# A change to a kernel

A Trainium2 kernel in raw Bass. Each change is traced through the code before it is run; then its result is given, and at the end why.

## The inputs

From the reference program:

~~~python
D_MODEL = 1024
BATCH = 1
SEQ = 256
DEPTH = 2
N_A_LAYERS = DEPTH // 2
N_B_LAYERS = DEPTH - N_A_LAYERS
A_CHUNK = 128
A_GROUPS = 8
A_WIDTH = 2 * D_MODEL
A_GROUP_DIM = A_WIDTH // A_GROUPS
B_HEADS = 16
B_HEAD_DIM = D_MODEL // B_HEADS
B_BLOCK = 256
B_TOPK = 3
B_QCHUNK = 32
N_EXPERTS = 64
TOP_K = 8
N_GROUPS = 8
TOPK_GROUPS = 4
EXPERT_DIM = 256
SHARED_DIM = 256
ROUTED_SCALE = 2.5
MOE_ROW_BLOCK = 128
RMS_EPS = 1e-6
LN_EPS = 1e-5
NEG_INF = -1e30
POOL_GROUPS = 4
POOL_GROUP_DIM = 128
POOL_WIDTH = POOL_GROUPS * POOL_GROUP_DIM
POOL_WINDOWS = (2, 4, 8, 16)
LRU_HEADS = 10
LRU_HEAD_DIM = 128
LRU_WIDTH = LRU_HEADS * LRU_HEAD_DIM
CONV_WIDTH = 4
LRU_C = 8.0
D_FF = 2816
EPS = 1e-6
IN_WIDTH = POOL_WIDTH + 2 * LRU_WIDTH + 2 * D_MODEL
_drawn_inputs = setup_inputs
def setup_inputs(seed=0):
    out = dict(first_inputs(seed))
    for name, value in second_inputs(seed + 1).items():
        if name != "x":
            out[name + "_2"] = value
    return out
def setup_inputs(seed=0):
    import zlib
    import numpy as np
    out = dict(_drawn_inputs(seed))
    spreads = {}
    factors = {'norm_mix': 8.0,
     'norm_ffn': 2.809,
     'a_b_in': 8.0,
     'a_ln_g': 8.0,
     'a_ln_b': 8.0,
     'a_b_s': 8.0,
     'kv_norm': 8.0,
     'kv_ada_b': 8.0,
     'norm_ffn1_2': 4.689,
     'norm_mix_2': 3.841,
     'pool_b_2': 54.765,
     'conv_b_2': 3.251,
     'lru_b_a_2': 48.228,
     'lru_b_x_2': 24.067,
     'norm_ffn2_2': 5.632,
     'final_norm_2': 8.777}
    for name, (base, spread) in spreads.items():
        noise = np.random.default_rng([zlib.crc32(name.encode()), seed]).standard_normal(out[name].shape)
        drawn = base * np.exp(spread * noise) if base else spread * noise
        out[name] = __import__('jax').numpy.asarray(drawn.astype(out[name].dtype))
    for name, factor in factors.items():
        out[name] = (out[name] * factor).astype(out[name].dtype)
    return out
~~~

## The kernel

This version passes the check below. Parts that the changes do not touch are left out, as marked.

~~~python
import math
from contextlib import ExitStack
import concourse.bass as bass
from concourse import mybir
F32 = mybir.dt.float32
F32R = mybir.dt.float32r
U32 = mybir.dt.uint32
ALU = mybir.AluOpType
ACT = mybir.ActivationFunctionType
AX = mybir.AxisListType
P = 128
D = 1024
K = D // P
S = 256
TT = S // P
W = 256
# ... lines 17 to 27 left out
OVER = 32
# ... lines 29 to 31 left out
FF_UNITS = 2816 // W
POOL_UNITS = 512 // W
LRU_UNITS = 1280 // W
# ... lines 35 to 47 left out
GM_UNITS = 24
# ... lines 49 to 52 left out
HALF = 512
RMS_EPS = 1e-6
LN_EPS = 1e-5
NEG = -1e30
GONE = -3e38
# ... lines 58 to 63 stand in the diff
    over = [("over", j) for j in range(OVER)]
    kinds = ["BB"] * 2 + ["BO", "BO", "BB"] * 14 + ["BO"] * 4
    pairs = [tuple((base if c == "B" else over).pop(0) for c in kind) for kind in kinds]
    assert not base and not over
# ... lines 68 to 88 left out
class Books:
    def __init__(self):
        self.n = {}
        self.at = {}
    def book(self, what, key, count=1):
        self.at[what, key] = self.n.get(what, 0)
        self.n[what] = self.at[what, key] + count
    def own(self, bk, key, count=1):
        self.book(bk, key, count)
        self.book("own" + bk, key, count)
    def pair(self, key, count, own=True):
        book = self.own if own else self.book
# ... lines 101 to 103 left out
        for bk in "GUBM":
            self.own(bk, "norm_" + NORMS[n])
    def row(self, key):
        for bk in "MB":
            self.own(bk, "row_" + key)
    def swiglu(self, key, groups):
        self.book("unit", key, 3 * groups)
        self.book("down", key, groups)
        self.book("G", key, groups)
        self.book("U", key, groups)
def pair_bank(f):
    return "GU"[f % 2]
def gate_bank(hd):
    return "UG"[hd % 2]
def book_all():
# ... lines 119 to 131 left out
    for m in range(2):
        b.norm(1 + 2 * m)
        key = f"moe{m}"
# ... lines 135 to 137 left out
        for f, bk in enumerate("UGB"):
# ... lines 139 to 148 left out
        if m == 0:
# ... lines 150 to 152 left out
            b.book("down", "at", 4)
            b.pair("qkv", 12, own=False)
            for bk, count in (("G", PAIRS), ("U", PAIRS), ("B", PAIRS // 2), ("M", PAIRS // 2)):
                b.own(bk, "heads", count)
            b.row("at")
# ... lines 158 to 164 stand in the diff
        b.pair(f"in_{l}", IN_FIRST, own=False)
        for bk in "MB":
            b.own(bk, f"pool_{l}")
        b.pair(f"gates_{l}", LH)
        for f in range(IN_FIRST, IN_UNITS):
# ... lines 170 to 176 stand in the diff
        for bk in "GUBM":
            b.book("own" + bk, f"turned_{l}")
# ... lines 179 to 185 stand in the diff
    for n in range(1, groups):
        order += [("gate", n), ("up", n), ("down", n - 1)]
    return order + [("down", groups - 1)]
# ... lines 189 to 195 left out
def build(nc, A, out):
    b = book_all()
    with ExitStack() as ctx:
# ... lines 199 to 203 left out
        def over(name, home, at, shape, dt=F32):
            return nc.alloc_sbuf_tensor_at(name, shape, dt, offset=place[home] + 4 * at)
        def sem(name):
            return ctx.enter_context(nc.semaphore(name))
# ... lines 208 to 210 left out
        h_hi = sb("h_hi", [P, K, S], F32R)
        h_lo = sb("h_lo", [P, K, S], F32R)
# ... lines 213 to 216 left out
        arena = sb("arena", [P, 16448])
        ident = sb("ident", [P, P])
        ones = sb("ones", [P, P])
        mask = sb("mask", [P, KEYS])
        diag = sb("diag", [P, TT, P])
# ... lines 222 to 228 left out
        before = sb("before", [P, P])
# ... lines 230 to 242 left out
        gains = sb("gains", [P, 11, K])
# ... lines 244 to 254 left out
        stat = sb("stat", [P, 64])
        nmax = sb("nmax", [P, 2, 16])
        late_col = sb("late_col", [P, K])
        eps = sb("eps", [P, 2])
        bank = {
            "Y": ctx.enter_context(nc.psum_tensor("Y", [P, TT, D], F32)),
            "G": ctx.enter_context(nc.psum_tensor("G", [P, 2, S], F32)),
            "U": ctx.enter_context(nc.psum_tensor("U", [P, 2, S], F32)),
            "B": ctx.enter_context(nc.psum_tensor("B", [P, 2, S], F32)),
            "M": ctx.enter_context(nc.psum_tensor("M", [P, 2, S], F32)),
        }
        Y = bank["Y"]
# ... lines 267 to 306 left out
        score_halves = area(1024, S)
        fold = area(16384, E)
# ... lines 309 to 314 stand in the diff
        assert place["part_hi"] == place["ring"] + 4 * RING * UNIT
        assert place["part_lo"] == place["part_hi"] + 4 * SPLIT * UNIT
        wide = over("wide", "ring", 0, [P, RING + 2 * SPLIT, UNIT])
# ... lines 318 to 350 left out
        otok = area(0, TT, D)
        gain_diag = area(0, D)
        gain_row = area(0, D)
        gm_diag = area(8192, D)
        scaled_y = h[:].rearrange("p k s -> p (k s)").rearrange("p (t d) -> p t d", t=TT)
# ... lines 356 to 361 stand in the diff
            return [(a, end) for end, a in sorted(ends)]
        def base_wide(m):
# ... lines 364 to 388 left out
        half_done = sem("half_done")
        gain_ready = sem("gain_ready")
        final_in = sem("final_in")
        filled = {n: sem("filled" + n) for n in "YGUBM"}
        drained = {n: sem("drained" + n) for n in "YGUBM"}
# ... lines 394 to 403 left out
        cact_ready = sem("cact_ready")
        x_ready = sem("x_ready")
# ... lines 406 to 411 stand in the diff
        pick_ready = sem("pick_ready")
        row_list = sem("row_list")
# ... lines 414 to 451 left out
        def arrival(n, turn=0):
            at = order.index(("unit", n)) if n < GM_UNITS else n + FIRST
            return at % RING, turn * (16 * PER_TURN // RING) + 16 * (at // RING + 1)
        def wait_done(eng, n, turn=0):
            eng.wait_ge(unit_done, turn * PER_TURN + (n + 1))
        def wait_full(eng, bk, key, i=0):
            eng.wait_ge(filled[bk], i + (b.at["own" + bk, key] + 1))
        def wait_pair_full(eng, key, f):
            wait_full(eng, pair_bank(f), key, f // 2)
        def wait_drained(eng, bk, key, i=0):
            eng.wait_ge(drained[bk], i + (b.at[bk, key] + 1))
        def wait_pair_drained(eng, key, f):
            wait_drained(eng, pair_bank(f), key, f // 2)
        def wait_free(eng, bk, key, i=0):
            n = i + b.at[bk, key]
            if not (isinstance(n, int) and n == 0):
                eng.wait_ge(drained[bk], n)
# ... lines 469 to 471 left out
        gm = [(ws, A["a_w_s"][0].rearrange("g t s -> t g s")),
              (bs, A["a_b_s"][0]),
              (bias_u[:], A["a_b_in"][0].rearrange("(a n p c) -> a p n c", a=2, p=P, c=2)[0])]
# ... lines 475 to 485 left out
        for at, name in ((2, "norm_ffn"), (5, "norm_ffn1_2"), (7, "norm_mix_2"), (9, "norm_ffn2_2")):
# ... lines 487 to 555 left out
            def swiglu(groups, gate, up, down, gate0=None, up0=None, down0=None):
                part = {"gate": (gate, K), "up": (up, K), "down": (down, 2)}
                first = {"gate": gate0 or gate, "up": up0 or up, "down": down0 or down}
                turns = (groups - 2) // GROUPS_PER_TURN
                seq = swiglu_order(groups)
                for p, n in seq[:5]:
                    load((first[p] if n == 0 else part[p][0])(n), part[p][1])
                at = state[0]
                with eng.Fori(0, turns) as i:
                    for j, (p, n) in enumerate(seq[5:5 + PER_TURN]):
                        load(part[p][0](i * GROUPS_PER_TURN + n), part[p][1], at + j, i)
                state[0] = at + turns * PER_TURN
                for p, n in seq[5 + turns * PER_TURN:]:
                    load(part[p][0](n), part[p][1])
# ... lines 570 to 658 left out
        def _(eng):
# ... lines 660 to 695 left out
            for m in range(LAYERS):
                def load_over(j, to, src, landing):
                    index = bass.IndirectOffsetOnAxis(ap=over_row[:, m, j:j + 1], axis=0)
# ... lines 699 to 712 left out
                for j in range(OVER):
                    if j + 1 < OVER:
                        load_over_wide(j + 1)
# ... lines 716 to 722 stand in the diff
                    rounded[0] += 1
                    if n >= b.n["unit"]:
                        continue
                    slot, landing = arrival(n, turn)
                    eng.wait_ge(landed[slot], landing)
# ... lines 728 to 745 stand in the diff
                for q, bk in enumerate("GUBM"):
                    wait_full(eng, bk, "norm_" + NORMS[n])
                    for dst, gain, shift in outs:
                        for c in range(2):
                            k = 2 * q + c
                            o = eng.activation(dst[:, k, :], bank[bk][:, c, :], ACT.Identity, scale=gain[:, k:k + 1],
                                               bias=shift[:, k:k + 1] if shift is not None else 0.0)
                    o.then_inc(drained[bk], 1)
            def vec(v):
                return ada[:, v * K:(v + 1) * K]
            def experts(m):
                key = f"moe{m}"
                coef_m, shift = coef[:, 1 + 2 * m], vec(3 + 6 * m)
                def gather_out(nb, f, bk="M"):
                    wait_full(eng, bk, f"{key}g{nb}_{f}")
                    for c in range(2):
                        k = 2 * f + c
                        o = eng.activation(gathered[nb % 2][:, k, :], bank[bk][:, c, :], ACT.Identity,
                                           scale=coef_m[:, k:k + 1], bias=shift[:, k:k + 1])
                    o.then_inc(drained[bk], 1)
# ... lines 766 to 797 left out
            def swiglu(key, groups):
                turns = (groups - 2) // GROUPS_PER_TURN
                silu_group(key, 0)
                silu_group(key, 1)
                with eng.Fori(0, turns) as i:
                    for g in range(GROUPS_PER_TURN):
                        silu_group(key, 2 + g, i)
                rounded[0] += (turns - 1) * PER_TURN
                for n in range(2 + turns * GROUPS_PER_TURN, groups):
                    silu_group(key, n)
# ... lines 808 to 855 left out
            for m in range(2):
# ... lines 857 to 872 left out
                if m == 0:
# ... lines 874 to 889 left out
                    def exponents(pair):
                        eng.wait_ge(nmax_ready, pair + 1)
                        q = pair % 2
                        for head in range(2):
                            for t in range(TT):
                                i = 2 * t + head
                                o = eng.activation(prob[:, q, head, spans[t]], smx[:, q, head, spans[t]], ACT.Exp,
                                                   bias=nmax[:, q, 4 + i:5 + i], accum_out=nmax[:, q, 8 + i:9 + i])
# ... lines 898 to 910 left out
                    def turned(pair):
                        for head, bk in enumerate("GU"):
                            wait_full(eng, bk, "heads", pair)
                            eng.activation(pt[:, pair % 2, head, :], bank[bk][:].rearrange("p a s -> p (a s)")[:, 0:KEYS],
                                           ACT.Copy).then_inc(drained[bk], 1)
                    def heads_out(pair):
                        bk = "BM"[pair % 2]
                        wait_full(eng, bk, "heads", pair // 2)
                        eng.activation(ot[:, pair, :], bank[bk][:, 0, :], ACT.Copy).then_inc(drained[bk], 1)
# ... lines 920 to 927 left out
                    heads_out(PAIRS - 2)
                    heads_out(PAIRS - 1)
# ... lines 930 to 944 stand in the diff
                    bk = pair_bank(f)
                    wait_done(eng, unit + f)
                    if f < 2:
                        eng.activation(pl0[:, 2 * f:2 * f + 2, PADP:], bank[bk][:], ACT.Copy).then_inc(drained[bk], 1)
                    elif f < 7:
                        g = 2 * (f - 2)
                        eng.activation(u_lru[:, g:g + 2, PADC:], bank[bk][:], ACT.Copy).then_inc(drained[bk], 1)
                    else:
                        g = 2 * (f - 7)
                        eng.activation(gl[:, g:g + 2, :], bank[bk][:], ACT.Gelu_apprx_tanh).then_inc(drained[bk], 1)
# ... lines 955 to 957 left out
                for hd in range(LH):
# ... lines 959 to 962 left out
                    eng.activation(ia[:, hd, :], bank[bk][:, 1, :], ACT.Sigmoid, bias=bx[:, l, hd:hd + 1])\
                       .then_inc(drained[bk], 1)
# ... lines 965 to 979 left out
                for j, bk in enumerate("GUBM"):
                    eng.activation(quarter(gpool, j), spread(j), ACT.Sigmoid).then_inc(drained[bk], 1)
                for q in range(4):
                    wait_done(eng, unit + IN_UNITS + 4 + q)
                    next_hi()
                    if q == 1:
                        eng.wait_ge(square_ready, l + 1)
                        eng.activation(tl, tl, ACT.Sqrt).then_inc(root_ready, 1)
                for j in range(4):
# ... lines 989 to 998 stand in the diff
        @block.tensor
        def _(eng):
            mm = eng.matmul
            def wait_unit(n, turn=0):
                eng.wait_ge(lo_ready, turn * PER_TURN + (n + 1))
                return part_hi[:, n % SPLIT, :], part_lo[:, n % SPLIT, :]
            def exact(out, w, x, start, stop, **more):
                mm(out, lhsT=w[0], rhs=x[0], start=start, stop=False, **more)
                mm(out, lhsT=w[0], rhs=x[1], start=False, stop=False, **more)
                return mm(out, lhsT=w[1], rhs=x[0], start=False, stop=stop, **more)
            def up_matmuls(parts, bk, stride2, ready=None, h_parts=(h_hi, h_lo), between=None):
                hi, lo = h_parts
                u = [view_a(p) for p in parts]
# ... lines 1012 to 1018 stand in the diff
                    if c == 0 and between is not None:
                        between()
                last.then_inc(unit_done, 1)
            def rows_matmuls(parts, bk, bias=None, ready=None, h_parts=(h_hi, h_lo)):
                hi, lo = h_parts
                u = [view_a(p) for p in parts]
                for t in range(TT):
                    ts = slice(t * P, (t + 1) * P)
                    if bias is not None:
                        row, bias_parts = bias
                        for i, v in enumerate(bias_parts):
                            mm(bank[bk][:, t, :], lhsT=row, rhs=v[:], start=(i == 0), stop=False)
                    for k in range(K):
                        if ready is not None and t == 0:
                            eng.wait_ge(h_ready, ready + k // 2 + 1)
# ... lines 1034 to 1036 left out
            def down_matmuls(parts, rows, first, end, to=None, halves=False):
                u = [view_b(p) for p in parts]
                for t in range(TT):
                    ts = slice(t * P, (t + 1) * P)
                    for half in range(2):
                        hs = slice(half * HALF, (half + 1) * HALF)
                        o = Y[:, t, hs] if to is None else to(2 * t + half)
# ... lines 1044 to 1050 stand in the diff
                eng.wait_ge(rows_ready, turn * GROUPS_PER_TURN + (n + 1))
                return lambda c: (rows_hi[:, n % 2, c, :], rows_lo[:, n % 2, c, :])
            def h_rows(q):
                return lambda c: (h_hi[:, 2 * q + c, :], h_lo[:, 2 * q + c, :])
            def norm_turn(n):
                i = TURNED.index(n)
                for t in range(TT):
                    eng.wait_ge(diag_ready, TT * i + t + 1)
                    for k in range(K):
                        bk = "GUBM"[k // 2]
                        if t == 0 and k % 2 == 0:
                            wait_free(eng, bk, "norm_" + NORMS[n])
                        o = mm(bank[bk][:, k % 2, t * P:(t + 1) * P], lhsT=x[:, t, k::K], rhs=diag[:, t, :], start=True,
# ... lines 1064 to 1069 stand in the diff
                    for q, bk in enumerate("GU"):
                        parts = wait_unit(unit0 + max(3 * n - 1, 0) + q, turn)
                        wait_free(eng, bk, key, turn * GROUPS_PER_TURN + n)
# ... lines 1073 to 1079 stand in the diff
                up_part(0, rdy=ready)
                group(1)
                turns = (groups - 2) // GROUPS_PER_TURN
                with eng.Fori(0, turns) as i:
                    for g in range(GROUPS_PER_TURN):
                        group(2 + g, i)
                for n in range(2 + turns * GROUPS_PER_TURN, groups):
                    group(n)
                down_part(groups - 1, end=True)
            def experts(m, ready):
# ... lines 1090 to 1112 left out
                def shared_down(rows, parts, n):
                    t, half = n // 2, n % 2
                    ts, hs = slice(t * P, (t + 1) * P), slice(half * HALF, (half + 1) * HALF)
# ... lines 1116 to 1183 left out
                            last = mm(bank["G"][rows], lhsT=gathered[p // 2 % 2][:, k, at:at + SLOTS], rhs=units[tile][:, :, k, :],
                                      start=(k == 0), stop=(k == K - 1), skip_group_check=True)
# ... lines 1186 to 1345 left out
            for m in range(2):
# ... lines 1347 to 1389 left out
                def turn(pair):
# ... lines 1391 to 1397 left out
                def values(pair):
# ... lines 1399 to 1409 left out
                    last.then_inc(filled[bk], 1)
                for pair in range(PAIRS):
                    if pair + 2 < PAIRS:
                        scores(pair + 2)
                    turn(pair)
                    if pair >= 1:
                        values(pair - 1)
                values(PAIRS - 1)
                for q in range(4):
# ... lines 1419 to 1428 stand in the diff
                    if f < IN_FIRST:
# ... lines 1430 to 1436 stand in the diff
                        for n, bk in enumerate("MB"):
                            wait_free(eng, bk, f"pool_{l}")
                            for c in range(2):
                                g = 2 * n + c
                                last = mm(bank[bk][:, c, :], lhsT=poolw[:, g, :], rhs=pools_of(g), start=True, stop=True)
                            last.then_inc(filled[bk], 1)
                        for hd in range(LH):
# ... lines 1444 to 1447 left out
                            mm(bank[bk][:, 1, :], lhsT=wx[:, hd, :], rhs=vconv[:, hd, :], start=True, stop=True)\
                                .then_inc(filled[bk], 1)
                for bk in "GUBM":
                    wait_free(eng, bk, f"gp_{l}")
                for q in range(4):
                    down_matmuls(wait_unit(unit + 12 + q), h_rows(q), q == 0, q == 3, spread)
                for q in range(4):
                    down_matmuls(wait_unit(unit + 16 + q), h_rows(q), q == 0, q == 3)
                down = b.at["down", f"mix_{l}"]
                for bk in "GUBM":
                    wait_free(eng, bk, f"yp_{l}")
                for q in range(POOL_UNITS):
                    down_matmuls(wait_unit(unit + 20 + q), split_rows(down + q), q == 0, q == POOL_UNITS - 1, spread)
                wait_drained(eng, "Y", f"gl_{l}")
                for q in range(LRU_UNITS):
                    down_matmuls(wait_unit(unit + 22 + q), split_rows(down + 2 + q), q == 0, q == LRU_UNITS - 1,
                                 halves=q == LRU_UNITS - 1)
                for t in range(TT):
                    eng.wait_ge(sum_ready, TT * l + t + 1)
                    for k in range(K):
                        bk = "GUBM"[k // 2]
                        if t == 0 and k % 2 == 0:
                            wait_drained(eng, bk, f"yp_{l}")
                        o = eng.transpose(bank[bk][:, k % 2, t * P:(t + 1) * P], gpool[:, t, k::K], ident[:])
# ... lines 1472 to 1480 stand in the diff
            def link(ins):
                steps[0] += 1
                ins.then_inc(dve_step, 1)
                eng.wait_ge(dve_step, steps[0])
# ... lines 1485 to 1506 left out
            def next_lo(count=1, turn=0, shared=True):
                for _ in range(count):
                    n = split_off[0]
                    split_off[0] += 1
                    if n >= b.n["unit"]:
                        continue
                    slot, _ = arrival(n)
                    eng.wait_ge(hi_ready, turn * PER_TURN + (n + 1))
                    eng.tensor_tensor(part_lo[:, n % SPLIT, :], ring[:, slot, :], part_hi[:, n % SPLIT, :].bitcast(F32),
                                      ALU.subtract).then_inc(lo_ready, 1)
                    if shared and n < 2 * ADA_MORE and n % 2 == 0:
                        add_share(ADA_FIRST + n // 2)
            def split(src, n, read=None, turn=0):
# ... lines 1520 to 1524 left out
                eng.tensor_tensor(rows_lo[:, n % 2], src, hi.bitcast(F32), ALU.subtract).then_inc(rows_ready, 1)
            def split_h(src, key, hi=h_hi, lo=h_lo):
                halves = []
                for q, bk in enumerate("GUBM"):
                    part = slice(2 * q, 2 * q + 2)
                    if key is None:
                        eng.wait_ge(query_out, q + 1)
                    else:
                        wait_drained(eng, bk, key)
                    halves.append(mark(eng.tensor_copy(hi[:, part, :], src[:, part, :])))
                    if q:
                        lo_h(src, q - 1, halves, hi, lo)
                lo_h(src, 3, halves, hi, lo)
            def lo_h(src, q, halves, hi, lo):
                part = slice(2 * q, 2 * q + 2)
                eng.wait_ge(dve_step, halves[q])
                eng.tensor_tensor(lo[:, part, :], src[:, part, :], hi[:, part, :].bitcast(F32), ALU.subtract)\
                   .then_inc(h_ready, 1)
            def norm_scale(n, tiles=(1,)):
                for t in tiles:
                    eng.wait_ge(rms_ready, TT * n + t + 1)
# ... lines 1546 to 1573 stand in the diff
                i4 = turn * GROUPS_PER_TURN
                next_lo(1, turn)
                wait_drained(eng, "G", key, i4 + n)
                wait_done(eng, b.at["unit", key] + max(3 * n, 1), turn)
                eng.wait_ge(rows_ready, i4 + (b.at["down", key] + n))
                eng.tensor_tensor(hidden, silu, bank["U"][:], ALU.mult).then_inc(drained["U"], 1)
# ... lines 1580 to 1582 left out
            def swiglu(key, groups):
                turns = (groups - 2) // GROUPS_PER_TURN
                hidden_group(key, 1)
                with eng.Fori(0, turns) as i:
                    for g in range(GROUPS_PER_TURN):
                        hidden_group(key, 2 + g, i)
                split_off[0] += (turns - 1) * PER_TURN
                for n in range(2 + turns * GROUPS_PER_TURN, groups):
                    hidden_group(key, n)
            def add_late(n):
                dst, q = share(n // 4), n % 4
                for c in range(2):
                    eng.wait_ge(late_in[c], 16 * (n - FIRST + 1))
                    scale = cact[:, 2 * q + c:2 * q + c + 1]
# ... lines 1597 to 1650 left out
                    eng.scalar_tensor_tensor(out=swi[:, 2 + p % 2, :], in0=bank["G"][:, 1, :], scalar=slot_gate[:, p % 2:p % 2 + 1],
                                             in1=swi[:, p % 2, :], op0=ALU.mult, op1=ALU.mult).then_inc(drained["G"], 1)
# ... lines 1653 to 1826 left out
            for g in range(CHUNK_GROUPS):
# ... lines 1828 to 1831 left out
                eng.tensor_tensor(uu, uu, bank[bk][:], ALU.mult).then_inc(drained[bk], 1)
# ... lines 1833 to 1838 left out
                if g == 4:
                    eng.wait_ge(small_in, small_total)
# ... lines 1841 to 1847 stand in the diff
                key = f"moe{m}"
                norm_scale(1 + 2 * m)
# ... lines 1850 to 1940 left out
                for q in range(4):
                    wait_drained(eng, "B", "heads", q)
                    wait_drained(eng, "M", "heads", q)
                    split(ot[:, 2 * q:2 * q + 2, :], b.at["down", "at"] + q, b.at["unit", "at"] + 12 + q - 2 if q >= 2 else None)
                    if q in (1, 2):
# ... lines 1946 to 1972 stand in the diff
                next_lo()
                for f in range(2):
                    wait_pair_drained(eng, f"in_{l}", f)
                src = pl0
                for n in range(4):
# ... lines 1978 to 1980 left out
                    src = dst
# ... lines 1982 to 2004 left out
                unit, down = b.at["unit", f"mix_{l}"], b.at["down", f"mix_{l}"]
# ... lines 2006 to 2047 left out
                for j, bk in enumerate("GUBM"):
                    wait_drained(eng, bk, f"gp_{l}")
                    eng.tensor_tensor(quarter(gpool, j), quarter(gpool, j), spread(j), ALU.mult).then_inc(drained[bk], 1)
# ... lines 2051 to 2054 left out
                wait_drained(eng, "Y", f"gl_{l}")
                for bk in "GUBM":
                    wait_drained(eng, bk, f"yp_{l}")
                eng.wait_ge(half_done, b.at["half", f"lru_{l}"] + 1)
                for t in range(TT):
# ... lines 2060 to 2064 left out
                    eng.tensor_tensor(gpool[:, t, :], gpool[:, t, :], glru[:, t, :], ALU.add).then_inc(sum_ready, 1)
                for q, bk in enumerate("GUBM"):
                    wait_full(eng, bk, f"turned_{l}")
# ... lines 2068 to 2081 stand in the diff
                eng.scalar_tensor_tensor(out=otok[:, t, :], in0=x[:, t, :], scalar=rms[:, t:t + 1], in1=final_row,
                                         op0=ALU.mult, op1=ALU.mult).then_inc(out_ready, 1)
# ... lines 2084 to 2106 left out
~~~

## The check

Each version is built for the chip and then run in the instruction-level simulator with its race detector on. The run must end, and the outputs must be finite and agree with the reference within bounds. A version can fail by a data race, a semaphore race, a deadlock, NaN or inf, wrong values, a read of memory that it has not written, or a refusal by the build. The simulator fills memory that was never written with NaN and refuses most reads of bytes that still belong to an earlier tile.

## Change 1, to the kernel above

~~~diff
--- before.py
+++ after.py
@@ -58,6 +58,7 @@
 TOP = 3e38
 UPDATES = ["gm", "moe0", "at", "moe1", "fin", "ffn1_0", "mix_0", "ffn2_0", "ffn1_1", "mix_1", "ffn2_1"]
 NORMS = ["in"] + UPDATES
+SCALED = [n for n in range(5, len(NORMS) - 1)]
 TURNED = [n for n in range(len(NORMS)) if NORMS[n] not in ("moe1", "ffn2_1")]
 def moe_pairs():
     base = [("base", e) for e in range(E)]
@@ -158,7 +159,7 @@
     for l in range(LAYERS):
         b.norm(5 + 3 * l)
         b.swiglu(f"ffn1_{l}", FF_UNITS)
-        b.book("half", f"ffn1_{l}")
+        b.book("half", f"ffn1_{l}", 3)
         b.norm(6 + 3 * l)
         b.book("unit", f"mix_{l}", IN_UNITS + 8 + POOL_UNITS + LRU_UNITS + 4)
         b.book("down", f"mix_{l}", 2 + 5 + 4)
@@ -170,7 +171,7 @@
             b.book(pair_bank(f), f"in_{l}_{f}")
         b.book("Y", f"gl_{l}")
         b.book("half", f"lru_{l}")
-        b.book("half", f"mix_{l}")
+        b.book("half", f"mix_{l}", 3)
         for bk in "GUBM":
             b.book(bk, f"gp_{l}")
             b.book(bk, f"yp_{l}")
@@ -179,7 +180,7 @@
             b.book(bk, f"turned_{l}", 0)
         b.norm(7 + 3 * l)
         b.swiglu(f"ffn2_{l}", FF_UNITS)
-        b.book("half", f"ffn2_{l}")
+        b.book("half", f"ffn2_{l}", 3)
     return b
 def swiglu_order(groups):
     order = [("gate", 0), ("up", 0)]
@@ -309,6 +310,9 @@
         over_rank = area(896, TT, OVER)
         over_gate = area(960, TT, OVER)
         moe_bias, moe_row = area(1024, D), area(2048, D)
+        scaled_hi = over("scaled_hi", "h", 0, [P, TT, D], F32R)
+        scaled_lo = over("scaled_lo", "arena", 4096, [P, TT, D], F32R)
+        turn_ident = over("turn_ident", "diag", 0, [P, P], F32R)
         xr_hi = over("xr_hi", "h", 0, [P, TT, K, P], F32R)
         xr_lo = over("xr_lo", "arena", 14336, [P, TT, K, P], F32R)
         gathered = [over("gathered0", "h_hi", 0, [P, K, S]), over("gathered1", "h_lo", 0, [P, K, S])]
@@ -356,6 +360,7 @@
         final_row = area(3072, D)
         squares = stat[:, 56:58]
         rms = stat[:, 58:60]
+        half_square = stat[:, 62:64]
         def ring_pairs(m):
             r0 = (b.at["unit", f"moe{m}"] + 3 + FIRST) % RING
             ends = [(max((a - r0) % RING, (a + 1 - r0) % RING), a) for a in (0, 2)]
@@ -406,6 +411,13 @@
         sq_done = sem("sq_done")
         query_out = sem("query_out")
         rms_ready = sem("rms_ready")
+        x_half = sem("x_half")
+        root_over = sem("root_over")
+        scaled_round = sem("scaled_round")
+        scaled_ready = sem("scaled_ready")
+        out_round = sem("out_round")
+        lo_early = sem("lo_early")
+        turn_ready = sem("turn_ready")
         out_ready = sem("out_ready")
         route_consts = sem("route_consts")
         taken_ready = sem("taken_ready")
@@ -716,7 +728,7 @@
                     load_over_down(j)
         @block.scalar
         def _(eng):
-            rounded = [0]
+            rounded, squared = [0], [0]
             def next_hi(count=1, turn=0):
                 for _ in range(count):
                     n = rounded[0]
@@ -728,18 +740,55 @@
                     if n >= SPLIT:
                         eng.wait_ge(unit_done, turn * PER_TURN + (n - SPLIT + 1))
                     eng.activation(part_hi[:, n % SPLIT, :], ring[:, slot, :], ACT.Copy).then_inc(hi_ready, 1)
+            def square(src, junk, to):
+                squared[0] += 1
+                eng.activation(junk, src, ACT.Square, accum_out=to).then_inc(sq_done, 1)
+                eng.wait_ge(sq_done, squared[0])
             def norm_squares(n):
                 eng.activation(stat[:, 60:61], eps[:, 0:1], ACT.Sqrt)
                 for t in range(TT):
                     if n == 0:
                         eng.wait_ge(x_in, 16)
+                    elif n <= 5:
+                        eng.wait_ge(x_ready, TT * (n - 1) + t + 1)
                     else:
-                        eng.wait_ge(x_ready, TT * (n - 1) + t + 1)
-                    eng.activation(h[:, 4 * t:4 * t + 4, :].rearrange("p k s -> p (k s)"), x[:, t, :], ACT.Square,
-                                   accum_out=squares[:, t:t + 1]).then_inc(sq_done, 1)
-                    eng.wait_ge(sq_done, TT * n + t + 1)
+                        eng.wait_ge(x_half, 4 * (n - 6) + 2 * t + 2)
+                    square(x[:, t, :], h[:, 4 * t:4 * t + 4, :].rearrange("p k s -> p (k s)"), squares[:, t:t + 1])
                     eng.activation(rms[:, t:t + 1], squares[:, t:t + 1], ACT.Sqrt, bias=eps[:, 0:1], scale=1.0 / D)\
                        .then_inc(rms_ready, 1)
+            def scaled_out(n, t):
+                eng.wait_ge(root_over, TT * SCALED.index(n) + t + 1)
+                for half in range(2):
+                    hs = slice(half * HALF, (half + 1) * HALF)
+                    eng.activation(scaled_hi[:, t, hs], x[:, t, hs], ACT.Identity, scale=rms[:, t:t + 1]).then_inc(scaled_round, 1)
+            def norm_halves(n):
+                eng.activation(stat[:, 60:61], eps[:, 0:1], ACT.Sqrt)
+                for t in range(TT):
+                    for half in range(2):
+                        if n == 5:
+                            eng.wait_ge(x_ready, TT * (n - 1) + t + 1)
+                        else:
+                            eng.wait_ge(x_half, 4 * (n - 6) + 2 * t + half + 1)
+                        hs = slice(half * HALF, (half + 1) * HALF)
+                        junk = h[:, 4 * t + 2 * half:4 * t + 2 * half + 2, :].rearrange("p k s -> p (k s)")
+                        square(x[:, t, hs], junk, half_square[:, t:t + 1] if half == 0 else squares[:, t:t + 1])
+                        if half == 0:
+                            squared[0] += 1
+                            eng.activation(half_square[:, t:t + 1], half_square[:, t:t + 1], ACT.Identity, bias=eps[:, 0:1],
+                                           scale=1.0 / D).then_inc(sq_done, 1)
+                            if t:
+                                scaled_out(n, 0)
+                    eng.activation(rms[:, t:t + 1], squares[:, t:t + 1], ACT.Sqrt, bias=half_square[:, t:t + 1], scale=1.0 / D)\
+                       .then_inc(rms_ready, 1)
+                scaled_out(n, 1)
+            def gained_out(n, gain):
+                for k in range(K):
+                    bk = "GUBM"[k % 4]
+                    if k < 4:
+                        wait_full(eng, bk, "norm_" + NORMS[n])
+                    else:
+                        eng.wait_ge(lo_early, 4 * SCALED.index(n) + k - 3)
+                    eng.activation(h_hi[:, k, :], bank[bk][:, k // 4, :], ACT.Identity, scale=gain[:, k:k + 1]).then_inc(out_round, 1)
             def norm_out(n, outs, coefs=0):
                 if coefs:
                     eng.wait_ge(coef_ready, coefs)
@@ -930,15 +979,15 @@
                     next_hi(3)
             norm_squares(4)
             for l in range(LAYERS):
-                norm_squares(5 + 3 * l)
-                norm_out(5 + 3 * l, [(h, gains[:, 5 + l], None)])
+                norm_halves(5 + 3 * l)
+                gained_out(5 + 3 * l, gains[:, 5 + l])
                 next_hi()
                 eng.dma_start(wa, A["lru_w_a_2"][l].rearrange("a d e -> d a e")).then_inc(lru_in, 16)
                 eng.dma_start(wx, A["lru_w_x_2"][l].rearrange("a d e -> d a e")).then_inc(lru_in, 16)
                 eng.dma_start(poolw[:], A["pool_w_2"][l].rearrange("a d e -> d a e")).then_inc(lru_in, 16)
                 swiglu(f"ffn1_{l}", FF_UNITS)
-                norm_squares(6 + 3 * l)
-                norm_out(6 + 3 * l, [(h, gains[:, 7 + l], None)])
+                norm_halves(6 + 3 * l)
+                gained_out(6 + 3 * l, gains[:, 7 + l])
                 next_hi()
                 unit = b.at["unit", f"mix_{l}"]
                 def projected(f):
@@ -989,10 +1038,10 @@
                     last = eng.activation(quarter(glru, j), quarter(Y, j), ACT.Sigmoid)
                 last.then_inc(drained["Y"], 1)
                 next_hi(POOL_UNITS + LRU_UNITS + 4 - 1)
-                norm_squares(7 + 3 * l)
+                norm_halves(7 + 3 * l)
                 if l == LAYERS - 1:
                     eng.dma_start(final_row, A["final_norm_2"].partition_broadcast(P)).then_inc(final_in, 16)
-                norm_out(7 + 3 * l, [(h, gains[:, 9 + l], None)])
+                gained_out(7 + 3 * l, gains[:, 9 + l])
                 next_hi()
                 swiglu(f"ffn2_{l}", FF_UNITS)
             norm_squares(11)
@@ -1012,7 +1061,12 @@
                 for c in range(2):
                     cs = slice(c, None, 2) if stride2 else slice(c * P, (c + 1) * P)
                     for k in range(K):
-                        if ready is not None and c == 0:
+                        if isinstance(ready, str) and c == 0:
+                            if k < 4:
+                                eng.wait_ge(lo_early, 4 * SCALED.index(NORMS.index(ready)) + k + 1)
+                            else:
+                                wait_drained(eng, "GUBM"[k - 4], "norm_" + ready)
+                        elif ready is not None and c == 0:
                             eng.wait_ge(h_ready, ready + k // 2 + 1)
                         last = exact(bank[bk][:, c, :], [v[:, k, cs] for v in u], (hi[:, k, :], lo[:, k, :]),
                                      k == 0, k == K - 1)
@@ -1044,7 +1098,9 @@
                         for c in range(2):
                             hi, lo = rows(c)
                             last = exact(o, (hi[:, ts], lo[:, ts]), [v[:, c, hs] for v in u], first and c == 0, end and c == 1)
-                    if halves and t == 0:
+                        if halves == "each" and (t, half) != (1, 1):
+                            last.then_inc(half_done, 1)
+                    if halves is True and t == 0:
                         last.then_inc(half_done, 1)
                 last.then_inc(unit_done, 1)
             def split_rows(n, turn=0):
@@ -1064,6 +1120,19 @@
                                stop=True)
                         if t == 1 and k % 2:
                             o.then_inc(filled[bk], 1)
+            def scaled_turn(n):
+                i = SCALED.index(n)
+                for t in range(TT):
+                    eng.wait_ge(scaled_ready, TT * i + t + 1)
+                    for q, bk in enumerate("GUBM"):
+                        if t == 0:
+                            wait_free(eng, bk, "norm_" + NORMS[n])
+                        for c in range(2):
+                            o = bank[bk][:, c, t * P:(t + 1) * P]
+                            mm(o, lhsT=scaled_hi[:, t, 4 * c + q::K], rhs=turn_ident[:], start=True, stop=False)
+                            last = mm(o, lhsT=scaled_lo[:, t, 4 * c + q::K], rhs=turn_ident[:], start=False, stop=True)
+                        if t == 1:
+                            last.then_inc(filled[bk], 1)
             def swiglu(key, groups, ready):
                 unit0 = b.at["unit", key]
                 def up_part(n, turn=0, rdy=None):
@@ -1073,7 +1142,7 @@
                         up_matmuls(parts, bk, True, rdy if q == 0 else None)
                 def down_part(n, turn=0, end=False):
                     parts = wait_unit(unit0 + 3 * n + 4 - end * 2, turn)
-                    down_matmuls(parts, split_rows(b.at["down", key] + n, turn), n == 0, end, halves=end)
+                    down_matmuls(parts, split_rows(b.at["down", key] + n, turn), n == 0, end, halves="each" if end else False)
                 def group(n, turn=0):
                     up_part(n, turn)
                     down_part(n - 1, turn)
@@ -1419,10 +1488,11 @@
                     if q == 3:
                         row_fill("at")
                     down_matmuls(wait_unit(at0 + 12 + q), split_rows(b.at["down", "at"] + q), q == 0, q == 3, halves=q == 3)
+            eng.wait_ge(turn_ready, 1)
             for l in range(LAYERS):
-                norm_turn(5 + 3 * l)
-                swiglu(f"ffn1_{l}", FF_UNITS, 4 * (5 + 3 * l))
-                norm_turn(6 + 3 * l)
+                scaled_turn(5 + 3 * l)
+                swiglu(f"ffn1_{l}", FF_UNITS, NORMS[5 + 3 * l])
+                scaled_turn(6 + 3 * l)
                 unit = b.at["unit", f"mix_{l}"]
                 for f in range(IN_UNITS):
                     parts = wait_unit(unit + f)
@@ -1430,7 +1500,7 @@
                         wait_pair_free(eng, f"in_{l}", f)
                     else:
                         wait_free(eng, pair_bank(f), f"in_{l}_{f}")
-                    up_matmuls(parts, pair_bank(f), False, 4 * (6 + 3 * l) if f == 0 else None)
+                    up_matmuls(parts, pair_bank(f), False, NORMS[6 + 3 * l] if f == 0 else None)
                     if f == IN_FIRST - 1:
                         eng.wait_ge(lru_in, 48 * (l + 1))
                         eng.wait_ge(pooled_ready, l + 1)
@@ -1472,9 +1542,10 @@
                         if t == 1 and k % 2:
                             o.then_inc(filled[bk], 1)
                 for q in range(4):
-                    down_matmuls(wait_unit(unit + 27 + q), split_rows(down + 7 + q), q == 0, q == 3, halves=q == 3)
-                norm_turn(7 + 3 * l)
-                swiglu(f"ffn2_{l}", FF_UNITS, 4 * (7 + 3 * l))
+                    down_matmuls(wait_unit(unit + 27 + q), split_rows(down + 7 + q), q == 0, q == 3,
+                                 halves="each" if q == 3 else False)
+                scaled_turn(7 + 3 * l)
+                swiglu(f"ffn2_{l}", FF_UNITS, NORMS[7 + 3 * l])
         @block.vector
         def _(eng):
             steps = [0]
@@ -1546,28 +1617,59 @@
                     link(eng.reciprocal(rms[:, t:t + 1], rms[:, t:t + 1]))
                     if n in TURNED:
                         eng.tensor_scalar(diag[:, t, :], ident[:], rms[:, t:t + 1], None, ALU.mult).then_inc(diag_ready, 1)
+            def root_inverse(n, t):
+                eng.wait_ge(rms_ready, TT * n + t + 1)
+                eng.reciprocal(rms[:, t:t + 1], rms[:, t:t + 1]).then_inc(root_over, 1)
+            def scaled_rest(n, t):
+                i = TT * SCALED.index(n) + t
+                eng.wait_ge(root_over, i + 1)
+                for half in range(2):
+                    hs = slice(half * HALF, (half + 1) * HALF)
+                    eng.wait_ge(scaled_round, 2 * i + half + 1)
+                    o = eng.scalar_tensor_tensor(out=scaled_lo[:, t, hs], in0=x[:, t, hs], scalar=rms[:, t:t + 1],
+                                                 in1=scaled_hi[:, t, hs].bitcast(F32), op0=ALU.mult, op1=ALU.subtract)
+                o.then_inc(scaled_ready, 1)
+            def gained_rest(n, gain):
+                for k in range(K):
+                    bk = "GUBM"[k % 4]
+                    eng.wait_ge(out_round, K * SCALED.index(n) + k + 1)
+                    eng.scalar_tensor_tensor(out=h_lo[:, k, :], in0=bank[bk][:, k // 4, :], scalar=gain[:, k:k + 1],
+                                             in1=h_hi[:, k, :].bitcast(F32), op0=ALU.mult, op1=ALU.subtract)                       .then_inc(lo_early if k < 4 else drained[bk], 1)
+            def update_halves(key, norm, last_unit, gain):
+                for t in range(TT):
+                    for half in range(2):
+                        hs = slice(half * HALF, (half + 1) * HALF)
+                        if (t, half) == (1, 1):
+                            if norm in SCALED:
+                                root_inverse(norm, 0)
+                            else:
+                                norm_scale(norm, (0,))
+                            wait_done(eng, last_unit)
+                        else:
+                            eng.wait_ge(half_done, b.at["half", key] + 2 * t + half + 1)
+                        eng.scalar_tensor_tensor(out=x[:, t, hs], in0=Y[:, t, hs], scalar=gain, in1=x[:, t, hs], op0=ALU.mult,
+                                                 op1=ALU.add).then_inc(x_half, 1)
+                if norm in SCALED:
+                    scaled_rest(norm, 0)
+                    root_inverse(norm, 1)
+                    scaled_rest(norm, 1)
             def spread_gain(gain, to=gain_diag):
                 col = gain.unsqueeze(1).broadcast_to([P, P, K])
                 eng.tensor_tensor(to.rearrange("p (q k) -> p q k", k=K),
                                   ident[:].unsqueeze(2).broadcast_to([P, P, K]), col, ALU.mult).then_inc(gain_ready, 1)
-            def update(key, norm, last_unit, gain, row=None):
-                if row is not None:
-                    for half, bk in enumerate("MB"):
-                        wait_full(eng, bk, "row_" + row)
-                        eng.tensor_copy(gain_row[:, half * HALF:(half + 1) * HALF], bank[bk][:].rearrange("p a s -> p (a s)"))\
-                           .then_inc(drained[bk], 1)
-                    for bk in "MB":
-                        wait_drained(eng, bk, "row_" + row)
+            def update(key, norm, last_unit):
+                for half, bk in enumerate("MB"):
+                    wait_full(eng, bk, "row_" + key)
+                    eng.tensor_copy(gain_row[:, half * HALF:(half + 1) * HALF], bank[bk][:].rearrange("p a s -> p (a s)"))\
+                       .then_inc(drained[bk], 1)
+                for bk in "MB":
+                    wait_drained(eng, bk, "row_" + key)
                 eng.wait_ge(half_done, b.at["half", key] + 1)
                 for t in range(TT):
                     if t:
                         wait_done(eng, last_unit)
-                    if row is None:
-                        eng.scalar_tensor_tensor(out=x[:, t, :], in0=Y[:, t, :], scalar=gain, in1=x[:, t, :], op0=ALU.mult,
-                                                 op1=ALU.add).then_inc(x_ready, 1)
-                    else:
-                        link(eng.tensor_tensor(scaled_y[:, t, :], Y[:, t, :], gain_row, ALU.mult))
-                        eng.tensor_tensor(x[:, t, :], x[:, t, :], scaled_y[:, t, :], ALU.add).then_inc(x_ready, 1)
+                    link(eng.tensor_tensor(scaled_y[:, t, :], Y[:, t, :], gain_row, ALU.mult))
+                    eng.tensor_tensor(x[:, t, :], x[:, t, :], scaled_y[:, t, :], ALU.add).then_inc(x_ready, 1)
                     if t == 0:
                         norm_scale(norm, (0,))
             def hidden_group(key, n, turn=0):
@@ -1841,7 +1943,7 @@
                     modulation("ada_gm")
                     spread_gain(vec(2), gm_diag)
             next_lo()
-            update("gm", 1, GM_UNITS - 1, None, "gm")
+            update("gm", 1, GM_UNITS - 1)
             modulation("ada_ffn")
             coefficient(1, 2, 4)
             for m in range(2):
@@ -1946,27 +2048,24 @@
                         next_lo()
                     if q == 1:
                         spread_gain(vec(8))
-                update("at", 3, b.at["unit", "at"] + 15, None, "at")
+                update("at", 3, b.at["unit", "at"] + 15)
             eng.wait_ge(final_in, 16)
             for t in range(TT):
                 norm_scale(4, (t,))
                 eng.scalar_tensor_tensor(out=x[:, t, :], in0=x[:, t, :], scalar=rms[:, t:t + 1], in1=final_row,
                                          op0=ALU.mult, op1=ALU.mult).then_inc(x_ready, 1)
-            norm_scale(5, (0,))
-            next_lo()
+            eng.tensor_copy(turn_ident[:], ident[:]).then_inc(turn_ready, 1)
+            for t in range(TT):
+                root_inverse(5, t)
+                scaled_rest(5, t)
             for l in range(LAYERS):
-                norm_scale(5 + 3 * l)
-                if l:
-                    next_lo()
-                split_h(h, "norm_" + NORMS[5 + 3 * l])
-                next_lo()
+                gained_rest(5 + 3 * l, gains[:, 5 + l])
+                next_lo(2)
                 hidden_group(f"ffn1_{l}", 0)
                 swiglu(f"ffn1_{l}", FF_UNITS)
-                update(f"ffn1_{l}", 6 + 3 * l, b.at["unit", f"ffn1_{l}"] + 3 * FF_UNITS - 1, 0.5)
-                norm_scale(6 + 3 * l)
-                next_lo()
-                split_h(h, "norm_" + NORMS[6 + 3 * l])
-                next_lo()
+                update_halves(f"ffn1_{l}", 6 + 3 * l, b.at["unit", f"ffn1_{l}"] + 3 * FF_UNITS - 1, 0.5)
+                gained_rest(6 + 3 * l, gains[:, 7 + l])
+                next_lo(2)
                 for buf in (pl0, pl1, pl2):
                     link(eng.memset(buf[:, :, 0:PADP], 0.0))
                 link(eng.memset(u_lru[:, :, 0:PADC], 0.0))
@@ -2068,14 +2167,12 @@
                     split(bank[bk][:], down + 7 + q, unit + 25 + q)
                     if q in (1, 2):
                         next_lo(3 if q == 1 else 1)
-                update(f"mix_{l}", 7 + 3 * l, b.at["unit", f"mix_{l}"] + 30, 1.0)
-                norm_scale(7 + 3 * l)
-                next_lo()
-                split_h(h, "norm_" + NORMS[7 + 3 * l])
-                next_lo()
+                update_halves(f"mix_{l}", 7 + 3 * l, b.at["unit", f"mix_{l}"] + 30, 1.0)
+                gained_rest(7 + 3 * l, gains[:, 9 + l])
+                next_lo(2)
                 hidden_group(f"ffn2_{l}", 0)
                 swiglu(f"ffn2_{l}", FF_UNITS)
-                update(f"ffn2_{l}", 8 + 3 * l, b.at["unit", f"ffn2_{l}"] + 3 * FF_UNITS - 1, 0.5)
+                update_halves(f"ffn2_{l}", 8 + 3 * l, b.at["unit", f"ffn2_{l}"] + 3 * FF_UNITS - 1, 0.5)
             norm_scale(11)
             eng.wait_ge(final_in, 32)
             for t in range(TT):
~~~

### Trace

1. The hunks in order.
- `SCALED` is [5..10]. `half` is booked with count 3 for ffn1, mix and ffn2.
- New views: `scaled_hi` over `h`, `scaled_lo` over arena floats 4096..6143, `turn_ident` over `diag`, `half_square` = stat 62:64.
- Seven new semaphores.
- ACT: `square`, `norm_squares` waiting on `x_half`, `scaled_out`, `norm_halves`, `gained_out`.
- PE: string `ready`, `halves == "each"`, `scaled_turn`, `turn_ready`.
- DVE: `root_inverse`, `scaled_rest`, `gained_rest`, `update_halves`, a reduced `update`, and `next_lo(2)`.

2. Bookings of `half_done`. "each" increments at (0,0), (0,1) and (1,0), three in all, and (1,1) carries only `unit_done`. DVE waits at+1, at+2, at+3, then `wait_done(last_unit)`. The other callers shown pass `q == 3` or `q == LRU_UNITS - 1`, real booleans, so `halves is True` still fires once per call. The counts agree.

3. `x_half`. There are six calls of `update_halves`, four increments each. Norm 6 waits 1..4, norm 7 waits 5..8, norm 10 waits 17..20. `norm_squares(11)` waits 4*5+2t+2 = 22 and 24. Norm 5 waits `x_ready` 9 and 10: four updates give 8 and the fin loop adds two. Agreement.

4. ACT statistics. Does `Sqrt` read `half_square` too early? Half 0 is squared and waited for. The in-place Identity adds one to both `squared` and `sq_done`, and the half 1 `square` waits for a count that includes it. Then rms = sqrt(sq1/D + sq0/D + eps), which is the right value with eps added once. That read is ordered.

5. Deadlock between ACT and DVE, norm 6 (index 1, i = 2, 3).
- DVE updates (0,0), (0,1), (1,0), then `root_inverse(6,0)` waits `rms_ready` 13. ACT provides it after `x_half` 2.
- ACT at t=1, half 0 needs `x_half` 3, already given, then `scaled_out` waits `root_over` 3, which DVE gives.
- DVE writes (1,1). ACT takes `x_half` 4 and gives `rms_ready` 14. `scaled_rest(6,0)` waits `scaled_round` 5 and 6. `root_inverse(6,1)` gives `root_over` 4, ACT rounds t=1 to 7 and 8, and DVE finishes.

Norm 5: ACT's `scaled_out(5,0)` waits `root_over` 1. DVE reaches it after both fin tiles, which need `final_in` 16 and `rms_ready` 9 and 10 from `norm_squares(4)`. Norm 10 uses index 5, `root_over` 11 and 12, `scaled_round` 21..24. There is no cycle.

6. Same-engine reads after writes. The Trainium skill's Vector page warns that a `[P,1]` result read by the next op is stale without a semaphore. `scaled_rest` waits `root_over` before using `rms`, so that case is covered. The new `x` reaches DVE's later read through `x_half`, ACT, then `scaled_round` or `rms_ready`.

7. Overlap in `h`. Junk for (t, half) covers h planes 4t+2half and the next one; `scaled_hi[:, t]` covers 4t..4t+3. Tile 0 is overwritten only after both of its squares were waited for through `sq_done`; the t=1 junk is planes 4..7, disjoint from `scaled_hi[:, 0]`. PE readers of the preceding norm's `scaled_hi` precede the `half_done` of the new update. Nothing printed reads `h` as the norm output in these layers, since `gained_out` and `gained_rest` write `h_hi` and `h_lo` directly.

8. `turn_ident` over `diag`. Is `diag` rewritten later? `norm_scale` writes it only for n in `TURNED`; after the tensor_copy the only remaining call is for 11, which is excluded. Norm 3's PE reads are finished long before. PE waits `turn_ready` 1 ahead of its first use.

9. `scaled_turn` mapping. Bank q, plane c holds features 4c+q::8; `gained_out` reads bank k%4, plane k//4, so k = 4c+q. This equals the old k::K order for h plane k. Each 128-column group is start then stop, closed before the next start in that bank. The PSUM page says `first_mm` clears bits, not data, so finished columns stay. The second product adds the low part on bits just set. Both operands are F32R, at most 128 columns.

10. Bank collisions. The PSUM page says ACT and DVE reads of one bank × quadrant collide too. ACT reads G at k=0; DVE reads G after `out_round` 1, while ACT is on U. ACT returns to G at k=4 only after `lo_early` 4i+1, DVE's k=0 read. DVE's k=4 read follows `out_round` 5. U, B and M repeat this with k=5..7 and `lo_early` 2..4. DVE reads Y[:,0,0:512] while PE writes the next 512 floats; each half is exactly 2 KiB, its own bank. No overlap in time in one bank.

11. Release and use of the banks. `drained[bk]` rises once per norm, at k=4..7, after both planes were read by both engines, matching one booking per bank. PE's first gate matmul needs G free, hence k=4 done; planes 0..3 wait `lo_early`, 4..7 wait `drained` of G, U, B, M. `h_hi` reaches PE through DVE's wait on `out_round`. PE's next write to Y follows `scaled_ready` of tile 1, after DVE's (1,1) update.

12. `next_lo`. Each norm formerly had two calls, around `split_h`; now `next_lo(2)` follows. ACT still does `next_hi()` after its norm output, and `gained_rest` needs no weight unit. Unit counts are unchanged and no cycle arises.

13. `scaled_lo` in the arena. `final_row` ends at float 4096, where `scaled_lo` begins. `wa` and `wx` are live across norm 6, and their places are left out, so no overlap is shown. Other uses of stat are also left out. PE's reads of `scaled_lo` precede `filled`, which orders the later printed pad memsets and the weight DMAs behind them.

14. Numerics. hi + lo of x·rms times a rounded identity recovers x·rms to near fp32, then gain is applied once in each part. Values remain those of the reference within rounding.

15. Weighing. The riskiest new access is the two-engine read of one PSUM bank in the gained stage, closed by `eng.wait_ge(lo_early, 4 * SCALED.index(n) + k - 3)`. The remaining uncertainty is the unprinted arena layout. The forecast is a pass.

Verdict before the run: it passes the check (chance of passing: 84 in 100).

### Result

The version passed the check.

## Why change 1 passed

A near version failed with a data race:

~~~text
PsumBankConflict: PSUM bank conflict (core 0): DVE READ(G) and the earlier Activation READ(G) both use PSUM bank 4, partitions 0-31, and nothing orders them: the earlier instruction is Activation instruction #945 and engine DVE is only synchronized with Activation instructions through #944.
Prior Instruction I-4289 : ACT Activation out=[dt.float32r@h_hi_set+256:[[2048, 128], [1, 256]]] in=[dt.float32@G_set+256:[[512, 128], [1, 256]], 0, dt.float32@gains_set+41:[[88, 128], [1, 1]], 0] func=ActivationFunctionType.Identity  update:S[out_round]++1
[cut]
~~~

From that version to this one (the hunks that bear on the fault; one other is left out):

~~~diff
--- before.py
+++ after.py
@@ -417,4 +417,5 @@
         scaled_ready = sem("scaled_ready")
         out_round = sem("out_round")
+        lo_early = sem("lo_early")
         turn_ready = sem("turn_ready")
         out_ready = sem("out_ready")
@@ -782,9 +783,11 @@
                 scaled_out(n, 1)
             def gained_out(n, gain):
-                for q, bk in enumerate("GUBM"):
-                    wait_full(eng, bk, "norm_" + NORMS[n])
-                    for c in range(2):
-                        k = 2 * q + c
-                        eng.activation(h_hi[:, k, :], bank[bk][:, c, :], ACT.Identity, scale=gain[:, k:k + 1]).then_inc(out_round, 1)
+                for k in range(K):
+                    bk = "GUBM"[k % 4]
+                    if k < 4:
+                        wait_full(eng, bk, "norm_" + NORMS[n])
+                    else:
+                        eng.wait_ge(lo_early, 4 * SCALED.index(n) + k - 3)
+                    eng.activation(h_hi[:, k, :], bank[bk][:, k // 4, :], ACT.Identity, scale=gain[:, k:k + 1]).then_inc(out_round, 1)
             def norm_out(n, outs, coefs=0):
                 if coefs:
@@ -1060,5 +1063,8 @@
                     for k in range(K):
                         if isinstance(ready, str) and c == 0:
-                            wait_drained(eng, "GUBM"[k // 2], "norm_" + ready)
+                            if k < 4:
+                                eng.wait_ge(lo_early, 4 * SCALED.index(NORMS.index(ready)) + k + 1)
+                            else:
+                                wait_drained(eng, "GUBM"[k - 4], "norm_" + ready)
                         elif ready is not None and c == 0:
                             eng.wait_ge(h_ready, ready + k // 2 + 1)
@@ -1119,12 +1125,12 @@
                 for t in range(TT):
                     eng.wait_ge(scaled_ready, TT * i + t + 1)
-                    for k in range(K):
-                        bk = "GUBM"[k // 2]
-                        if t == 0 and k % 2 == 0:
+                    for q, bk in enumerate("GUBM"):
+                        if t == 0:
                             wait_free(eng, bk, "norm_" + NORMS[n])
-                        o = bank[bk][:, k % 2, t * P:(t + 1) * P]
-                        mm(o, lhsT=scaled_hi[:, t, k::K], rhs=turn_ident[:], start=True, stop=False)
-                        last = mm(o, lhsT=scaled_lo[:, t, k::K], rhs=turn_ident[:], start=False, stop=True)
-                        if t == 1 and k % 2:
+                        for c in range(2):
+                            o = bank[bk][:, c, t * P:(t + 1) * P]
+                            mm(o, lhsT=scaled_hi[:, t, 4 * c + q::K], rhs=turn_ident[:], start=True, stop=False)
+                            last = mm(o, lhsT=scaled_lo[:, t, 4 * c + q::K], rhs=turn_ident[:], start=False, stop=True)
+                        if t == 1:
                             last.then_inc(filled[bk], 1)
             def swiglu(key, groups, ready):
@@ -1625,12 +1631,9 @@
                 o.then_inc(scaled_ready, 1)
             def gained_rest(n, gain):
-                for q, bk in enumerate("GUBM"):
-                    wait_full(eng, bk, "norm_" + NORMS[n])
-                    for c in range(2):
-                        k = 2 * q + c
-                        eng.wait_ge(out_round, K * SCALED.index(n) + k + 1)
-                        o = eng.scalar_tensor_tensor(out=h_lo[:, k, :], in0=bank[bk][:, c, :], scalar=gain[:, k:k + 1],
-                                                     in1=h_hi[:, k, :].bitcast(F32), op0=ALU.mult, op1=ALU.subtract)
-                    o.then_inc(drained[bk], 1)
+                for k in range(K):
+                    bk = "GUBM"[k % 4]
+                    eng.wait_ge(out_round, K * SCALED.index(n) + k + 1)
+                    eng.scalar_tensor_tensor(out=h_lo[:, k, :], in0=bank[bk][:, k // 4, :], scalar=gain[:, k:k + 1],
+                                             in1=h_hi[:, k, :].bitcast(F32), op0=ALU.mult, op1=ALU.subtract)                       .then_inc(lo_early if k < 4 else drained[bk], 1)
             def update_halves(key, norm, last_unit, gain):
                 for t in range(TT):
~~~

The fragile place is the stage where Activation and DVE both read each normalised bank. In the near version, Activation read both planes of G back to back. Besides `filled`, DVE waited only for the first plane's `out_round`, so its read of G could meet Activation's read of the second. The message fits: instruction #945 writes `h_hi_set+256` from `G_set+256`, which is k = 1, plane 1. DVE was ordered only through #944, likely the k = 0 write.

Here `bk = "GUBM"[k % 4]` puts k and k + 4 in one bank. Activation takes G, U, B, M, and returns to G only after `eng.wait_ge(lo_early, 4 * SCALED.index(n) + k - 3)`. At k = 4 that is 4i + 1, raised by DVE's k = 0 read. DVE's k = 4 read waits for `out_round` 8i + 5 and raises `drained["G"]`. So every pair of reads of one bank is ordered both ways. `scaled_turn` fills the planes to match with `4 * c + q::K`, and the first matmuls wait on `lo_early` or `drained` for the plane they use.

The deciding rule is in the message and in the Trainium skill's PSUM page: reads by two engines of one bank and quadrant collide, even at disjoint columns. The page measured `PSUM_COLLISION` for such pairs. The near version on a chip: not run.

The trace in hindsight. Step 10 decided it: it named the read-read collision and closed it with the `lo_early` count, which is the near version's fault exactly. Step 9 matched the plane order that this needs, and step 11 the releases.

Step 8 is false in one count: "the only remaining call is for 11". Two `norm_scale` calls remain, `norm_scale(norm, (0,))` inside the last `update_halves` and `norm_scale(11)`. Both are for norm 11, outside `TURNED`, so its conclusion stands.

Step 13 rested on left-out lines for `wa`, `wx` and other uses of `stat`; the simulator run settles those doubts as far as the checker sees. It settles nothing about the chip.

To carry over. When one engine's PSUM read is split so that a second engine reads the same data plane by plane, check that the first engine's next read of that same bank waits for the second engine's read, or the second engine's read waits for it, since disjoint columns and read-only access do not prevent a collision.
